# A change to a kernel

A Trainium2 kernel in raw Bass. Each change is traced through the code before it is run; then its result is given, and at the end why.

## The inputs

From the reference program:

~~~python
D_MODEL = 1024
BATCH = 1
SEQ = 2048
DEPTH = 1
EXPAND = 2
D_MIX = EXPAND * D_MODEL
D_CONV = D_MIX // 2
D_GMLP = D_MIX - D_CONV
CONV_GROUPS = 8
CONV_GROUP_DIM = D_CONV // CONV_GROUPS
GMLP_HEADS = 8
GMLP_HEAD_DIM = D_GMLP // GMLP_HEADS
CONV_WIDTH = 31
CONV_HALF = CONV_WIDTH // 2
CHUNK = 128
EPS = 1e-6
D_IN = 3 * D_CONV + 3 * D_GMLP
SPLITS = (D_CONV, 2 * D_CONV, 3 * D_CONV, 3 * D_CONV + D_GMLP, 3 * D_CONV + 2 * D_GMLP)
_first_inputs = first_inputs
_narrow_inputs = first_inputs
D_MIX_2 = D_MODEL
HYENA_WIDTH = D_MIX_2 // 2
POOL_WIDTH = D_MIX_2 - HYENA_WIDTH
HYENA_ORDER = 2
N_DIRECTIONS = 2
SHORT_CONV = 3
FILTER_EMB = 33
FILTER_BANDS = (FILTER_EMB - 1) // 2
FILTER_HIDDEN = 64
FAST_DECAY_PCT = 0.3
SLOW_DECAY_PCT = 1.5
DECAY_TARGET = 1e-2
POOL_WINDOWS = (2, 4, 8, 16)
POOL_GROUP = POOL_WIDTH // len(POOL_WINDOWS)
HYENA_IN = (HYENA_ORDER + 1) * HYENA_WIDTH
PROJ_WIDTH = HYENA_IN + HYENA_WIDTH + 2 * POOL_WIDTH
GRID_W = 64
ATT_HEADS = 8
def setup_inputs(seed=0):
    out = dict(first_inputs(seed))
    for name, value in second_inputs(seed + 1).items():
        if name != "x":
            out[name + "_2"] = value
    for name, value in third_inputs(seed + 2).items():
        if name != "x":
            out[name + "_3"] = value
    return out
def setup_inputs(seed=0):
    import zlib
    import numpy as np
    out = dict(_drawn_inputs(seed))
    spreads = {}
    factors = {'b_out_3': 8.0}
    for name, (base, spread) in spreads.items():
        noise = np.random.default_rng([zlib.crc32(name.encode()), seed]).standard_normal(out[name].shape)
        drawn = base * np.exp(spread * noise) if base else spread * noise
        out[name] = __import__('jax').numpy.asarray(drawn.astype(out[name].dtype))
    for name, factor in factors.items():
        out[name] = (out[name] * factor).astype(out[name].dtype)
    return out
~~~

## The kernel

This version passes the check below. Parts that the changes do not touch are left out, as marked.

~~~python
import math
from contextlib import ExitStack
import numpy as np
import concourse.bass as bass
from concourse import mybir
F32 = mybir.dt.float32
F32R = mybir.dt.float32r
ACT = mybir.ActivationFunctionType
ALU = mybir.AluOpType
AXX = mybir.AxisListType.X
S_LEN = 2048
D = 1024
# ... lines 13 to 20 left out
    def up(self, ev):
        self.n[0] += self.step
        if self.c.counting:
            assert ev not in self.at, ev
            self.at[ev] = self.n[0]
        assert self.at[ev] == self.n[0], ev
        return self.sem, self.step
# ... lines 28 to 34 left out
    def wait_ge(self, sem, value):
        return self
    def then_inc(self, sem, value):
        return self
# ... lines 39 to 45 left out
        self.c, self.banks = c, banks
        self.restart()
        self.bank, self.before = {}, {}
# ... lines 49 to 53 left out
        self.before[key] = self.held.get(b)
# ... lines 55 to 61 left out
    c.nc, c.A, c.counting = nc, A, True
# ... lines 63 to 70 left out
    def dsig(name, on=None):
        return sig(name, on, 16)
    c.sig, c.dsig = sig, dsig
# ... lines 74 to 78 left out
    c.banks = Banks(c, c.P)
# ... lines 80 to 113 left out
    c.by_act, c.by_dve = sig("bank_read_by_act"), sig("bank_read_by_dve")
# ... lines 115 to 123 left out
    return c.by_act[key] if key in c.by_act.at else c.by_dve[key]
def take_bank(e, c, key, banks=None):
    banks = banks or c.banks
    p = banks.take(key)
    before = banks.before[key]
# ... lines 129 to 134 left out
class Stream:
    def __init__(self, c, blk, off, ring, tiles, ahead):
        self.c, self.blk, self.ring, self.tiles = c, blk, ring, tiles
        self.raw = c.view(f"wraw_{blk}", off, 2, 1024)
        self.H = c.view(f"wsplit_{blk}", off + 2048, ring, 2048, r=True)
# ... lines 140 to 156 left out
    def high(self, e, n):
        c = self.c
        e.wait_ge(*c.w_raw[n % 2][self.blk, n])
        e.activation(self.H[:, n % self.ring, 0:1024], self.raw[:, n % 2, :], ACT.Copy).then_inc(*c.w_hi.up((self.blk, n)))
    def low(self, e, n):
        c = self.c
        e.wait_ge(*c.w_hi[self.blk, n])
        e.tensor_tensor(self.H[:, n % self.ring, 1024:2048], self.raw[:, n % 2, :], self.H[:, n % self.ring, 0:1024],
                        ALU.subtract).then_inc(*c.w_lo.up((self.blk, n)))
    def cols(self, e, p, n, tb, pieces=range(8)):
        c, s = self.c, n % self.ring
        for k in pieces:
            wh, wl = self.H[:, s, k * 128:(k + 1) * 128], self.H[:, s, 1024 + k * 128:1024 + (k + 1) * 128]
# ... lines 170 to 173 left out
    def rows(self, e, out, n, i):
        c, s = self.c, n % self.ring
        tb, j = i // 4, (i % 4) * 128
        for k in range(8):
            hh, hl = c.HH[tb][:, k, j:j + 128], c.HL[tb][:, k, j:j + 128]
            wh = self.H[:, s:s + 2, k * 128:(k + 1) * 128]
            wl = self.H[:, s:s + 2, 1024 + k * 128:1024 + (k + 1) * 128]
# ... lines 181 to 184 left out
def out_half(e, c, p, KT, yh, yl, WO, h, before=None):
    for k in range(KT):
# ... lines 187 to 191 left out
        t = e.matmul(p[:, :], yl(k), wh, start=False, stop=k == KT - 1)
# ... lines 193 to 197 left out
def transform_constants():
# ... lines 199 to 228 left out
    for b in range(32):
        for q in range(2):
            j = 2 * b + q
            re, im = slice(64 * q, 64 * q + 32), slice(64 * q + 32, 64 * q + 64)
            if j:
                th = TWO_PI * ((n2 * (j + 128 * k2)) % 4096) / 4096
                cs, sn = np.cos(th), np.sin(th)
                wx[re, b, 0, q], wx[im, b, 0, q] = cs, sn
                wx[re, b, 1, q], wx[im, b, 1, q] = -sn, cs
                wi[0, q, :, b, q, 0, :], wi[1, q, :, b, q, 0, :] = cs.T, -sn.T
                wi[0, q, :, b, q, 1, :], wi[1, q, :, b, q, 1, :] = sn.T, cs.T
# ... lines 240 to 260 left out
    L = S_LEN
# ... lines 262 to 275 left out
    k["k_dec"] = np.concatenate([dec[tf.T], dec[tb.T]], 0)
# ... lines 277 to 324 left out
def b1_layout(c):
    L = c.b1 = K()
    R0, R2, view, take = c.R0, c.R2, c.view, c.take
    param_cols(c)
    L.ss, L.rstd = view("b1_ss", take(16), 16), view("b1_rstd", take(16), 16)
    L.ms, L.cs = view("b1_ms", take(16), 16), view("b1_cs", take(8), 8)
    L.rows = [view(f"b1_x{i}", R0 + 16384 + i * 1024, 1024) for i in range(16)]
    L.wa = view("w_ada", R0, 4, 8, 512)
    L.xt = [view(f"x_t{tb}", o, 8, 512) for tb, o in enumerate((R2 + 10240, R2 + 14336, R0 + 16384, R0 + 24576))]
    L.wg = [view(f"w_gate{q}", R2 + 1024 * q, 8, 128) for q in range(2)]
# ... lines 335 to 337 left out
    L.W = Stream(c, 1, R2, 4, tiles, lambda n: 2 if n > 40 and n % 2 else 1)
    L.srow = view("ada_row", R2 + 8192, 2048)
    L.grow, L.brow = view("gate_row_sb", R2 + 10240, 1024), view("gate_bias", R2 + 11264, 1024)
    L.tmp = view("ht_tmp", R2 + 6144, 4, 512)
    L.junk = view("b1_junk", R2 + 6144, 1024)
    L.praw = view("par_raw", R2 + 8192, 4, 128)
    o = R2 + 10240
    L.AP = [view("conv_in0", o, 2080), view("conv_in1", o + 2080, 2080)]
    L.CV = view("conv_acc", o + 4160, 2048)
    L.sgt = view("b1_sig", o + 6208, 2, 512)
    L.ost = view("b1_ost", o + 7232, 2, 512)
    L.bst = view("v_stats", take(384), 16, 24)
    L.mv, L.rs = view("v_mv", take(32), 16, 2), view("v_rs", take(16), 16)
    L.s2 = view("x1_ss", take(32), 2, 16)
    L.WO = view("wo1", R0, 16, 2048, r=True)
    L.woraw = view("wo1_raw", R2 + 12288, 4, 1024)
    L.LD = view("o1_ld", R2, 4, 1024)
    L.BT, L.wsT = view("sg_bias", R2 + 4096, 8, 128), view("w_s_t", R2 + 5120, 8, 128)
    L.fg, L.gate = view("final_g", R2 + 6144, 1024), view("gate_b", R2 + 7168, 1024)
    p = [R2 + 8192, R2 + 12288]
    L.yh = [view(f"o1_yh{q}", p[q], 2, 1024, r=True) for q in range(2)]
    L.yl = [view(f"o1_yl{q}", p[q] + 2048, 2, 1024, r=True) for q in range(2)]
    L.sq = [view(f"o1_sq{q}", p[q] + 1024, 1024) for q in range(2)]
    L.red = [view(f"o1_red{q}", p[q] + 3072, 256) for q in range(2)]
    L.mu = [view(f"o1_mu{q}", p[q] + 3328, 128) for q in range(2)]
    L.rsd = [view(f"o1_rsd{q}", p[q] + 3456, 128) for q in range(2)]
    L.X, L.CB = view("o1_x", R2 + 16384, 1024), [L.LD[:, 0, :], view("o1_conv", R2 + 17408, 1024)]
    L.T = [view(f"o1_t{q}", p[q], 1024) for q in range(2)] * 8
    L.T[15] = L.CB[1]
    L.sq0 = view("o1_sq_first", p[0] + 2048, 1024)
    L.GR = c.nc.dram_tensor("gate_row", (1024,), F32, kind="Internal").ap()
    L.VR = c.nc.dram_tensor("v_rows", (S_LEN, D), F32, kind="Internal").ap()
    L.slots, n = [], 0
# ... lines 371 to 385 left out
    L.conv, jobs = {}, []
    for at, s in enumerate(L.slots):
        many = {"glu": 4, "a": 4, "gate": 4, "bg": 2, "u": 2, "v": 6, "conv": 62}.get(s[0], 0)
        L.conv[at], jobs = jobs[:many], jobs[many:]
        if s[0] == "conv":
            jobs = [(s[1], h, j) for h in range(2) for j in range(31)]
    L.conv_rest = jobs
    L.ostr, L.sgr, L.sg_user = {}, {}, {}
# ... lines 394 to 401 left out
    L.ost_at = {n: s for s, n in L.ostr.items()}
    sig, dsig = c.sig, c.dsig
    L.par_zero, L.par_ld, L.par_tr = sig("par_zero"), dsig("par_ld"), sig("par_turned")
    L.x_ld = [dsig(f"x_ld{q}") for q in range(4)]
    L.ost_out = [dsig(f"b1_out{q}", L.x_ld[q]) for q in range(2)]
    L.wa_ld = [dsig(f"w_ada_ld{q}") for q in range(2)]
    L.brow_ld = dsig("gate_bias_ld")
    L.stat, L.scaled = sig("b1_row_stats"), sig("b1_rows_scaled")
    L.ada, L.ms_done = sig("ada_done"), sig("ada_shift_scale")
    L.gate_st = dsig("gate_row_st")
    L.pads = sig("conv_pads")
    L.conv_step = sig("conv_step")
    L.cv_out = [dsig(f"conv_out{h}") for h in range(2)]
    L.ws_ld = [dsig(f"w_scale_ld{q}", s) for q, s in enumerate(L.wa_ld + [L.brow_ld, L.gate_st])]
    L.bn = sig("v_stats_done")
    L.wo_ld = [dsig(f"wo_ld{r}") for r in range(4)]
    L.wo_hi, L.wo_lo_dve, L.wo_lo_pool = sig("wo_hi"), sig("wo_lo_dve"), sig("wo_lo_pool")
    c.wo_ld, c.wo_hi, c.wo_lo_dve, c.wo_lo_pool = L.wo_ld, L.wo_hi, L.wo_lo_dve, L.wo_lo_pool
    L.mv_done, L.o_ld, L.c_ld = sig("v_mean_var"), [dsig(f"o1_ld{q}") for q in range(4)], dsig("o1_const_ld")
    L.o_act, L.o_dve, L.o_pool, L.o_pe = sig("o1_act"), sig("o1_dve"), sig("o1_pool"), sig("o1_pe")
    L.x_in = [dsig(f"x_in{q}", s) for q, s in enumerate(L.cv_out + L.o_ld[2:4])]
    L.cv_ld = [L.o_ld[0], dsig("o1_conv_ld", L.brow_ld)]
    L.xin, L.x1_st = dsig("o1_x_ld"), dsig("x1_st")
def b1_sp(e, c):
    L, A = c.b1, c.A
# ... lines 427 to 475 left out
    L = c.b1
# ... lines 477 to 484 left out
    L = c.b1
# ... lines 486 to 491 left out
    L = c.b1
    e.dma_start(L.CB[i % 2].rearrange("p (k t) -> p k t", k=8), by_channels(c.Y[0:8], i)).then_inc(*L.cv_ld[i % 2].up(("conv", i)))
def b1_gate_load(e, c, i):
    L = c.b1
    e.dma_start(L.LD[:, 1, :].rearrange("p (k t) -> p k t", k=8), by_channels(c.GD[0:8], i)).then_inc(*L.o_ld[1].up(i))
def b1_v_load(e, c, i):
    L = c.b1
    e.dma_start(L.LD[:, 2, :], L.VR[i * 128:(i + 1) * 128, :]).then_inc(*L.o_ld[2].up(i))
def b1_u_load(e, c, i):
    L = c.b1
    e.dma_start(L.LD[:, 3, :].rearrange("p (k t) -> p k t", k=8), by_channels(c.Y[8:16], i)).then_inc(*L.o_ld[3].up(i))
def b1_out_sp(e, c):
    L = c.b1
# ... lines 505 to 507 left out
    for i in range(16):
        if i < 15:
# ... lines 510 to 513 left out
            if i == 14:
                c.b2.W.load(e, 0)
# ... lines 516 to 519 left out
        if i == 15:
            e.wait_ge(*L.o_dve["l0", 15])
            c.b2.W.load(e, 1)
# ... lines 523 to 536 left out
    L = c.b1
    return [c.proj[1, 46, ("v", 14)], c.w_lo[1, 47], c.by_act["v", 46, 3, 14], L.bn[3, 14, 1], L.cv_out[0][7], L.cv_out[1][7],
            L.ost_out[0].end(), L.ost_out[1].end(), L.wo_lo_dve[1, 10], L.wo_lo_pool[1, 11]]
def b1_act(e, c):
    L, A, col = c.b1, c.A, c.col
# ... lines 542 to 557 left out
    def factors(h):
        e.wait_ge(*L.stat["sq", 8 * h + 7])
        hs = slice(8 * h, 8 * h + 8)
# ... lines 561 to 570 left out
    e.activation(L.cs, col("c"), ACT.Silu).then_inc(*L.stat.up("cs"))
# ... lines 572 to 640 left out
    L = c.b1
    if r >= 2:
        e.wait_ge(*L.ost_out[r % 2][1, r - 2])
        before = L.ost_at[r - 2]
# ... lines 645 to 647 left out
    L = c.b1
# ... lines 649 to 651 left out
    L, A = c.b1, c.A
# ... lines 653 to 669 left out
    L, q = c.b1, i % 2
# ... lines 671 to 680 left out
    L, q = c.b1, i % 2
# ... lines 682 to 691 left out
def b1_out_act(e, c):
    L, A = c.b1, c.A
# ... lines 694 to 706 left out
        e.activation(T, L.X, ACT.Square, accum_out=s).then_inc(*L.o_act.up(("xsq", i)))
# ... lines 708 to 711 left out
        e.activation(T, L.X, ACT.Square, accum_out=L.s2[:, 1, i:i + 1]).then_inc(*L.o_act.up(("x1sq", i)))
# ... lines 713 to 720 left out
    for i in range(16):
        if i < 15:
            b1_squares(e, c, i + 1)
        else:
            e.wait_ge(*L.o_pool["l1", 15])
            c.b2.W.high(e, 0)
# ... lines 727 to 734 left out
    c.b2.W.high(e, 1)
# ... lines 736 to 738 left out
def b1_dve(e, c):
    L, col = c.b1, c.col
# ... lines 741 to 800 left out
    for at, s in enumerate(L.slots):
# ... lines 802 to 817 left out
        elif s[0] == "v":
            kind, n, g, i = s
            r = L.ostr[s]
            if (g == 2 and i) or (g == 3 and i == 0):
                q = (i // 2 if g == 2 else 8) - 1
                qs = slice(128 * q, 128 * q + 128)
# ... lines 824 to 837 left out
def b1_wo_low(e, c, k, done):
    L = c.b1
    e.wait_ge(*L.wo_hi[1, k])
    e.tensor_tensor(L.WO[:, k, 1024:2048], L.woraw[:, k % 4, :], L.WO[:, k, 0:1024], ALU.subtract).then_inc(*done.up((1, k)))
def b1_first_dve(e, c, i):
    L = c.b1
# ... lines 844 to 847 left out
    elif i == 6:
        e.wait_ge(*L.c_ld["ws"])
        for g in range(2):
            e.wait_ge(*L.o_pe["sum", g])
            for j in range(4):
                h = 4 * g + j
                done = c.by_dve.up(("sum", g)) if j == 3 else L.o_dve.up(("bt", h))
                e.scalar_tensor_tensor(L.BT[:, h, :], c.banks["sum", g][:, j * 128:(j + 1) * 128], lbc[:, h:h + 1], L.BT[:, h, :],
                                       ALU.mult, ALU.add).then_inc(*done)
# ... lines 857 to 862 left out
    L, q = c.b1, i % 2
# ... lines 864 to 880 left out
def b1_norm_dve(e, c, i):
    L, q = c.b1, i % 2
# ... lines 883 to 895 left out
    for h in range(8):
        g, j = h // 4, h % 4
        done = c.by_dve.up(("sp", i, g)) if j == 3 else L.o_dve.up(("vb", i, h))
        e.scalar_tensor_tensor(vb[:, h * 128:(h + 1) * 128], c.banks["sp", i, g][:, j * 128:(j + 1) * 128], lgc[:, h:h + 1],
                               L.BT[:, h, :], ALU.mult, ALU.add).then_inc(*done)
# ... lines 901 to 908 left out
    L = c.b1
# ... lines 910 to 950 left out
def b1_pool(e, c):
    L = c.b1
# ... lines 953 to 984 left out
    for i in range(16):
# ... lines 986 to 988 left out
        else:
            for n in range(2):
                c.b2.W.low(e, n)
# ... lines 992 to 995 left out
    L = c.b1
# ... lines 997 to 1000 left out
def b1_pe(e, c):
    L = c.b1
# ... lines 1003 to 1008 left out
    e.wait_ge(*L.stat["cs"])
    def ada(n):
        p = take_bank(e, c, ("ada", n))
        e.wait_ge(*L.ws_ld[n][n])
        for k in range(8):
            t = e.matmul(p[0:1, :], L.cs[:, k:k + 1], L.wa[:, n, k, :], start=k == 0, stop=k == 7)
# ... lines 1015 to 1076 left out
def b1_last_out(e, c):
    L = c.b1
    yh, yl, WO = L.yh[1], L.yl[1], L.WO
    p = [take_bank(e, c, ("out", 1, 15, h)) for h in range(2)]
    for k in range(16):
# ... lines 1082 to 1088 left out
        ks = slice((k % 8) * 128, (k % 8) * 128 + 128)
# ... lines 1090 to 1098 left out
def b1_gate_row(e, c, q):
    L = c.b1
    p = take_bank(e, c, ("gate", q))
    e.wait_ge(*L.wa_ld[q % 2][q])
    for k in range(8):
        t = e.matmul(p[0:1, 0:128], L.cs[:, k:k + 1], L.wg[q % 2][:, k, :], start=k == 0, stop=k == 7)
    t.then_inc(*L.ada.up(("gate", q)))
def b1_first_pe(e, c, i):
    L = c.b1
# ... lines 1108 to 1123 left out
    L = c.b1
# ... lines 1125 to 1134 left out
def x1_load(e, c, i):
# ... lines 1136 to 1138 left out
    e.dma_start(c.b2.rows[:, i % 8, :], c.X1[i * 128:(i + 1) * 128, :]).then_inc(*c.row_ld[i % 8].up((2, i)))
def x1_scaled(e, c, i):
    L = c.b2
# ... lines 1142 to 1144 left out
def x1_turn(e, c, n):
    L, tb, k = c.b2, n // 8, n % 8
# ... lines 1147 to 1161 left out
def b2_layout(c):
    L = c.b2 = K()
    R0, R2, view, sig, dsig = c.R0, c.R2, c.view, c.sig, c.dsig
# ... lines 1165 to 1167 left out
    L.W = Stream(c, 2, R2, 3, [(w_in, q * 128) for q in cols], lambda n: 1)
    o = R2 + 8192
    L.rows = view("b2_rows", o, 8, 1024)
# ... lines 1171 to 1175 left out
    L.WF, L.Z, L.H = view("mlp_w", o + 8256, 3, 128), view("mlp_z", o + 8640, 512), view("mlp_h", o + 9152, 512)
# ... lines 1177 to 1210 left out
    B = c.b1
# ... lines 1212 to 1232 left out
def o2_signals(c):
    L, B, H = c.b2, c.b1, c.hy
    dsig = c.dsig
    L.wo_ld = [dsig(f"wo2_ld{k}", s) for k, s in enumerate(c.wo_ld + B.o_ld)]
    L.u_ld, L.z_ld, L.yp_ld = dsig("y2_u_ld", H.u_ld[0]), [dsig(f"y2_z_ld{r}", H.a_ld[r]) for r in range(2)], [dsig(f"y2_p_ld{r}", H.a_ld[2 + r]) for r in range(2)]
    L.pg_ld, L.x_ld = dsig("post_g_ld", H.dec_ld[1]), [dsig("o2_x_ld0", B.xin), dsig("o2_x_ld1", H.dec_ld[0])]
    L.x2_st = [dsig(f"x2_st{r}", H.b_ld[r]) for r in range(2)]
# ... lines 1240 to 1243 left out
def mlp_loads(c):
    L, A = c.b2, c.A
# ... lines 1246 to 1253 left out
def b2_sp(e, c):
    L, A = c.b2, c.A
# ... lines 1256 to 1302 left out
def b2_act(e, c):
    L, B = c.b2, c.b1
    for s in L.slots:
# ... lines 1306 to 1345 left out
        elif s[0] == "mlp":
# ... lines 1347 to 1350 left out
            e.activation(L.H, L.V, ACT.Sin).then_inc(*L.mlp_act.up(s[1]))
            if layer == 2:
                e.wait_ge(*L.mlp_act[s[1]])
                e.dma_start(L.GG[:, m * 512:(m + 1) * 512], L.H).then_inc(*L.g_st.up(m))
# ... lines 1355 to 1363 left out
def b2_dve(e, c):
    L = c.b2
# ... lines 1366 to 1446 left out
def b2_pool(e, c):
    L = c.b2
# ... lines 1449 to 1466 left out
def b2_pe(e, c):
    L = c.b2
# ... lines 1469 to 1472 left out
    for s in L.slots:
# ... lines 1474 to 1487 left out
        elif s[0] == "mlp":
# ... lines 1489 to 1493 left out
            e.wait_ge(*(L.mlp_act[u - 1] if layer else L.z_ld0[u // 3]))
            e.matmul(p[:, :], L.WF[0:kk, layer, :], (L.H if layer else L.Z)[0:kk, :], start=True, stop=True).then_inc(*L.mlp_pe.up(u))
        elif s[0] == "turn":
            n = s[1]
            if n == 11:
                hy_filter(e, c, 0)
            tv = L.TT.rearrange("p (n j) -> p n j", j=16)
            for jg in range(4):
                p = take_bank(e, c, ("turn", n, jg))
                e.wait_ge(*L.taps[n, 2])
                for jj in range(4):
                    t = e.transpose(p[:, jj * 128:(jj + 1) * 128], tv[:, :, 4 * jg + jj], c.ident)
                t.then_inc(*L.turned.up((n, jg) if jg < 3 else n))
JOBS = [(0, 0), (0, 1), (1, 0), (1, 1), (0, 2), (0, 3), (1, 2), (1, 3)]
def hy_layout(c):
    L = c.hy = K()
    view, sig, dsig = c.view, c.sig, c.dsig
    o = [c.R0]
    def al(n):
        o[0] += n
        return o[0] - n
    L.G = view("hy_g", al(2048), 32, 64)
    L.KT, L.AK = view("hy_kt", al(4096), 32, 128), view("hy_ak", al(4096), 32, 128)
    L.KR, L.KI = view("hy_kr", al(4096), 32, 128), view("hy_ki", al(4096), 32, 128)
    L.AD, L.DD, L.T2 = view("hy_ad", al(4096), 32, 128), view("hy_dd", al(4096), 32, 128), view("hy_t2", al(4096), 32, 128)
    L.WX, L.WI = view("hy_wx", al(6144), 32, 192), view("hy_wi", al(4096), 32, 128)
    L.WP, L.DEC = view("hy_wp", al(1024), 2, 512), [view(f"hy_dec{q}", al(512), 512) for q in range(2)]
    L.U, L.GT = view("hy_u", al(4096), 2, 2048), view("hy_gate", al(2048), 2048)
    al(64)
    L.WK, L.WA, L.WAI = view("hy_wk", al(128), 128), view("hy_wa", al(256), 2, 128), view("hy_wai", al(256), 2, 128)
    L.dr, L.sg = view("hy_d", al(256), 2, 128), view("hy_sign", al(1), 1)
    L.DEC += [view(f"hy_dec{2 + q}", al(512), 512) for q in range(2)]
    L.SH = [c.nc.dram_tensor(f"sh{i}", (32, 128, 128), F32, kind="Internal").ap() for i in range(3)]
    L.gen_ld, L.ld, L.wx_ld, L.wi_ld = dsig("hy_gen_ld", c.b2.m_ld), dsig("hy_const_ld", c.b1.wa_ld[0]), dsig("hy_big_ld"), dsig("hy_wi_ld", c.b1.c_ld)
    L.dr_ld, L.dec_ld, L.dr_add = dsig("hy_d_ld"), [dsig(f"hy_dec_ld{r}") for r in range(2)] + [dsig("hy_dec_ld2", c.b1.cv_out[1]), dsig("hy_dec_ld3", c.b1.wa_ld[1])], sig("hy_d_added")
    B = c.b1
# ... lines 1530 to 1535 stand in the diff
def flat(v):
    return v.rearrange("p a b -> p (a b)")
def hy_phases(f):
    f("kgen", 0)
    f("da", 0)
    f("kspec", 0)
    f("kgen", 1)
    for i in range(8):
        f("db", i)
        if i < 7:
            f("da", i + 1)
        f("binv", i)
        if i < 7:
            f("kspec", i + 1)
        if i < 6:
            f("kgen", i + 2)
            f("ainv", i)
    f("ainv", 6)
    f("ainv", 7)
def hy_first_loads(e, c, tb):
    L, A, P = c.hy, c.A, c.b2
    if tb == 0:
        e.wait_ge(*P.g_st[3])
        for n, (dst, src) in enumerate([(L.WK, A["k_wk"]), (flat(L.WA), A["k_wa"]), (flat(L.WAI), A["k_wai"]), (L.sg, A["k_sg"])]):
            e.dma_start(dst, src).then_inc(*L.ld.up(n))
    elif tb == 1:
        e.wait_ge(*P.taps[10, 2])
        for h in range(2):
            e.dma_start(L.WP[64 * h:64 * h + 64, :, :], A["filt_w_out_2"][0].rearrange("k (o d n) -> k o d n", o=2, d=2)[:, :, h, :]) \
                .then_inc(*L.gen_ld.up(("wp", h)))
        hy_dec_load(e, c, 0, range(4))
        e.wait_ge(*c.proj[2, 23, 0])
        e.dma_start(flat(L.G[:, :, :]), P.GG).then_inc(*L.gen_ld.up("g"))
def hy_u_load(e, c, i):
    L = c.hy
    if i >= 2:
        e.wait_ge(*L.y_st[JOBS[i - 2][1] % 2][i - 2])
    e.dma_start(L.U[:, i % 2, :], c.GD[8 + JOBS[i][1]]).then_inc(*L.u_ld[i % 2].up(i))
def hy_dec_load(e, c, i, groups):
    L, A = c.hy, c.A
# ... lines 1576 to 1583 stand in the diff
    L = c.hy
    od, ch = JOBS[i]
    if i >= 2:
        e.wait_ge(*L.dr_add[i - 2])
    e.dma_start(L.dr[0:1, i % 2, :], c.A["hyena_d_2"][0, od:od + 1, ch * 128:(ch + 1) * 128]).then_inc(*L.dr_ld.up(i))
def hy_big_load(e, c, inverse):
    L, A = c.hy, c.A
    if not inverse:
        e.wait_ge(*c.proj[2, 23, 3])
        e.wait_ge(*c.w_lo[2, 23])
        e.dma_start(flat(L.WX[:, :, :]), A["k_wx"]).then_inc(*L.wx_ld.up(0))
    else:
        e.dma_start(flat(L.WI[:, :, :]), A["k_wi"]).then_inc(*L.wi_ld.up(0))
def hy_sp(e, c):
    L, A = c.hy, c.A
    def u_load(i):
# ... lines 1600 to 1605 stand in the diff
        for g in range(4):
            e.dma_start(L.KT[:, 8 * g:8 * g + 8, :], L.SH[0][8 * g:8 * g + 8, :, :].rearrange("b q n -> q b n")) \
                .then_inc(*L.k_ld[g].up(i))
    def d_load(i):
        if i:
            e.wait_ge(*L.pe["binv", i - 1, 7])
        e.wait_ge(*L.a_st[i, 3])
        for g in range(4):
            e.dma_start(L.DD[:, 8 * g:8 * g + 8, :], L.SH[1][8 * g:8 * g + 8, :, :].rearrange("b q n -> q b n")) \
                .then_inc(*L.a_ld[g].up(i))
# ... lines 1616 to 1627 stand in the diff
            e.wait_ge(*c.b2.st_out[11])
        e.dma_start(L.GT[:, :], c.GD[8 + 4 * (od + 1) + ch]).then_inc(*L.g_ld.up(i))
        if i < 6:
# ... lines 1631 to 1649 stand in the diff
        hy_d_row(e, c, i)
# ... lines 1651 to 1663 stand in the diff
        if name == "kgen":
            ak_free(i, "kgen")
            for g in range(8):
                e.wait_ge(*L.pe["wk", i, g])
                e.activation(flat(L.AK[:, 4 * g:4 * g + 4, :]), c.banks["wk", i, g][:, :], ACT.Copy).then_inc(*c.by_act.up(("wk", i, g)))
            rows = L.SH[0].rearrange("b q n -> (b q) n").rearrange("(p m) n -> p m n", m=32)
            if i:
                for g in range(4):
                    e.wait_ge(*L.k_ld[g][i - 1])
            for g in range(4):
                e.wait_ge(*c.by_act["wk", i, 2 * g + 1])
                e.dma_start(rows[:, 8 * g:8 * g + 8, :], L.AK[:, 8 * g:8 * g + 8, :]).then_inc(*L.k_st.up((i, g)))
            if i == 0:
                hy_big_load(e, c, True)
            if i < 7:
                d_row(i + 1)
        elif name == "da":
            if i:
                e.wait_ge(*L.a_st[i - 1, 3])
            for e_ in range(2):
                for jg in (1, 3):
                    n2 = 16 * e_ + 4 * jg
                    e.wait_ge(*L.pe["da", i, e_, jg])
                    e.activation(flat(L.AD[:, n2:n2 + 4, :]), c.banks["da", i, e_, jg][:, :], ACT.Copy).then_inc(*c.by_act.up(("da", i, e_, jg)))
            rows = L.SH[1].rearrange("b q n -> (b q) n").rearrange("(p m) n -> p m n", m=32)
            if i:
                for g in range(4):
                    e.wait_ge(*L.a_ld[g][i - 1])
            for g in range(4):
                e_, jg = g // 2, 2 * (g % 2)
                e.wait_ge(*c.by_dve["da", i, e_, jg])
                e.wait_ge(*c.by_act["da", i, e_, jg + 1])
                e.dma_start(rows[:, 8 * g:8 * g + 8, :], L.AD[:, 8 * g:8 * g + 8, :]).then_inc(*L.a_st.up((i, g)))
        elif name == "kspec":
            for g in range(1, 8, 2):
                e.wait_ge(*L.pe["ks", i, g])
                if i:
                    e.wait_ge(*L.prod[i - 1, g])
                p, ks = c.banks["ks", i, g], slice(4 * g, 4 * g + 4)
                for h in range(2):
                    hs = slice(64 * h, 64 * h + 64)
                    e.activation(flat(L.KR[hs, ks, :]), p[0:64, :], ACT.Copy).then_inc(*L.kr.up((i, g, "re", h)))
                    done = c.by_act.up(("ks", i, g)) if h else L.kr.up((i, g, "im", h))
                    e.activation(flat(L.KI[hs, ks, :]), p[64:128, :], ACT.Copy).then_inc(*done)
        elif name == "binv":
            ak_free(i, "binv")
            for g in range(8):
                e.wait_ge(*L.pe["binv", i, g])
                e.activation(flat(L.AK[:, 4 * g:4 * g + 4, :]), c.banks["bi", i, g][:, :], ACT.Copy).then_inc(*c.by_act.up(("bi", i, g)))
# ... lines 1713 to 1721 stand in the diff
    hy_phases(phase)
def hy_dve(e, c):
    L = c.hy
    def phase(name, i):
        od, ch = JOBS[i]
        if name == "kgen":
            if i:
# ... lines 1729 to 1737 stand in the diff
                    e.wait_ge(*L.dr_ld[i])
                    e.tensor_tensor(L.KT[0:1, 0, :], L.KT[0:1, 0, :], L.dr[0:1, i % 2, :], ALU.add).then_inc(*L.dr_add.up(i))
# ... lines 1740 to 1745 stand in the diff
                    e.wait_ge(*L.pe["da", i, e_, jg])
                    e.tensor_copy(flat(L.AD[:, n2:n2 + 4, :]), c.banks["da", i, e_, jg][:, :]).then_inc(*c.by_dve.up(("da", i, e_, jg)))
        elif name == "kspec":
            for g in range(0, 8, 2):
                e.wait_ge(*L.pe["ks", i, g])
                if i:
                    e.wait_ge(*L.prod[i - 1, g])
                p, ks = c.banks["ks", i, g], slice(4 * g, 4 * g + 4)
                for h in range(2):
                    hs = slice(64 * h, 64 * h + 64)
                    e.tensor_copy(flat(L.KR[hs, ks, :]), p[0:64, :]).then_inc(*L.kfix.up((i, g, "re", h)))
                    done = c.by_dve.up(("ks", i, g)) if h else L.kfix.up((i, g, "im", h))
                    e.tensor_copy(flat(L.KI[hs, ks, :]), p[64:128, :]).then_inc(*done)
            e.wait_ge(*c.by_dve["ks", i, 6])
            e.tensor_copy(L.KR[64:65, 0, :], L.KI[64:65, 0, :]).then_inc(*L.kfix.up((i, 0)))
            e.wait_ge(*L.kfix[i, 0])
            e.memset(L.KI[64:65, 0, :], 0.0).then_inc(*L.kfix.up((i, 1)))
            e.memset(L.KI[0:1, 0, :], 0.0).then_inc(*L.kfix.up((i, 2)))
        elif name == "db":
            e.wait_ge(*L.kfix[i, 2])
            for g in range(8):
                kr, ki = flat(L.KR[:, 4 * g:4 * g + 4, :]), flat(L.KI[:, 4 * g:4 * g + 4, :])
                if g % 2:
                    e.wait_ge(*c.by_act["ks", i, g])
                e.wait_ge(*L.pe["db", i, g])
                e.tensor_tensor(kr, c.banks["db1", i, g][:, :], kr, ALU.mult).then_inc(*c.by_dve.up(("db1", i, g)))
                e.scalar_tensor_tensor(ki, c.banks["db2", i, g][:, :], L.sg[:, 0:1], ki, ALU.mult, ALU.mult).then_inc(*c.by_dve.up(("db2", i, g)))
        elif name == "ainv":
            if i == 7:
                o2_weights_low(e, c)
            e.wait_ge(*L.g_ld[i])
            if od == 0:
                e.wait_ge(*L.pe["da", i, 1, 3])
            for jg in range(4):
                js = slice(jg * 512, (jg + 1) * 512)
                e.wait_ge(*L.pe["ainv", i, jg])
                e.tensor_tensor(L.U[:, i % 2, js], c.banks["ai", i, jg][:, :], L.GT[:, js], ALU.mult).then_inc(*c.by_dve.up(("ai", i, jg)))
    hy_phases(phase)
def hy_pool(e, c):
    L = c.hy
    def phase(name, i):
        if name == "db":
            for g in range(8):
                e.wait_ge(*c.by_dve["db2", i, g])
                e.tensor_tensor(flat(L.DD[:, 4 * g:4 * g + 4, :]), flat(L.KR[:, 4 * g:4 * g + 4, :]), flat(L.KI[:, 4 * g:4 * g + 4, :]),
                                ALU.add).then_inc(*L.prod.up((i, g)))
    hy_phases(phase)
def hy_filter(e, c, i):
    L = c.hy
    od, ch = JOBS[i]
    cs = slice(ch * 128, (ch + 1) * 128)
    e.wait_ge(*L.gen_ld.end())
    for g in range(8):
        p = take_bank(e, c, ("kg", i, g))
        for j in range(4):
            for h in range(2):
                rr = slice(64 * h, 64 * h + 64)
                t = e.matmul(p[rr, j * 128:(j + 1) * 128], L.G[rr, 4 * g + j, :], L.WP[rr, od, cs], start=True, stop=True)
        t.then_inc(*L.pe.up(("kg", i, g)))
def hy_pe(e, c):
    L = c.hy
    def phase(name, i):
        od, ch = JOBS[i]
        cs = slice(ch * 128, (ch + 1) * 128)
        if name == "kgen":
            if i:
                hy_filter(e, c, i)
            else:
                e.wait_ge(*L.ld.end())
            for g in range(8):
                p = take_bank(e, c, ("wk", i, g))
                e.wait_ge(*(c.by_dve["kg", i, g] if g else L.dr_add[i]))
                e.matmul(p[:, :], L.WK, flat(L.KT[:, 4 * g:4 * g + 4, :]), start=True, stop=True).then_inc(*L.pe.up(("wk", i, g)))
        elif name == "kspec":
            for g in range(8):
# ... lines 1821 to 1824 left out
                for j in range(4):
                    t = e.matmul(p[:, j * 128:(j + 1) * 128], L.WX[:, 4 * g + j, 0:128], L.KT[:, 4 * g + j, :], start=True, stop=True)
# ... lines 1827 to 1837 left out
        elif name == "db":
            for g in range(8):
# ... lines 1840 to 1842 left out
                for j in range(4):
                    bk, ps = 4 * g + j, slice(j * 128, (j + 1) * 128)
                    e.matmul(p1[:, ps], L.WX[:, bk, 0:128], L.DD[:, bk, :], start=True, stop=True)
                    t = e.matmul(p2[:, ps], L.WX[:, bk, 64:192], L.DD[:, bk, :], start=True, stop=True)
                t.then_inc(*L.pe.up(("db", i, g)))
        elif name == "binv":
            for g in range(8):
                p = take_bank(e, c, ("bi", i, g))
                e.wait_ge(*L.prod[i, g])
                if i == 0 and g == 0:
                    e.wait_ge(*L.wi_ld[0])
                for j in range(4):
                    bk = 4 * g + j
                    t = e.matmul(p[:, j * 128:(j + 1) * 128], L.WI[:, bk, :], L.DD[:, bk, :], start=True, stop=True)
                t.then_inc(*L.pe.up(("binv", i, g)))
        elif name == "ainv":
            for g in range(4):
                e.wait_ge(*L.b_ld[g][i])
            for jg in range(4):
                p = take_bank(e, c, ("ai", i, jg))
                for e_ in range(2):
                    n2 = 16 * e_ + 4 * jg
                    t = e.matmul(p[:, :], L.WAI[:, e_, :], flat(L.T2[:, n2:n2 + 4, :]), start=e_ == 0, stop=e_ == 1)
                t.then_inc(*L.pe.up(("ainv", i, jg)))
    hy_phases(phase)
def o2_weights(e, c, k):
    L = c.b2
    e.dma_start(L.woraw[k][:, 1024:2048], c.A["w_out_2"][0][k * 128:(k + 1) * 128, :]).then_inc(*L.wo_ld[k].up(k))
def o2_early_loads(e, c):
    L, H = c.b2, c.hy
    e.wait_ge(*H.pe["ks", 7, 7])
    for k in range(3):
        o2_weights(e, c, k)
    e.wait_ge(*H.a_st[7, 3])
    for q in range(2):
        e.wait_ge(*H.y_st[q].end())
        e.dma_start(L.UT[0][:, q, :], c.GD[4 + q]).then_inc(*L.u_ld.up(q))
def o2_more_loads(e, c):
    L, H = c.b2, c.hy
# ... lines 1882 to 1887 stand in the diff
    for q in range(2):
        e.dma_start(L.ZT[0][:, q, :], c.GD[q]).then_inc(*L.z_ld[0].up(q))
def o2_weights_low(e, c):
    L = c.b2
    for k in range(8):
        e.wait_ge(*c.wo_hi[2, k])
        e.scalar_tensor_tensor(L.WO[k][:, 1024:2048], L.woraw[k][:, 1024:2048], o2_gain(c, k), L.WO[k][:, 0:1024], ALU.mult, ALU.subtract) \
            .then_inc(*c.wo_lo_dve.up((2, k)))
def o2_gain(c, k):
    return c.col(("norm_h_g_2", "norm_p_g_2")[k // 4])[:, k % 4:k % 4 + 1]
def tile_rows(X, i):
    return X.rearrange("(n j) d -> j n d", j=16)[i]
# ... lines 1900 to 1906 stand in the diff
    for q in range(2):
        e.dma_start(L.ZT[1][:, q, :], c.GD[2 + q]).then_inc(*L.z_ld[1].up(q))
    e.wait_ge(*c.by_dve["ai", 7, 3])
    e.dma_start(L.pg, A["post_norm_g_2"][0, :].partition_broadcast(128)).then_inc(*L.pg_ld.up(0))
    def x_ld(i):
        if i >= 2:
            e.wait_ge(*L.x2_st[i % 2][i - 2])
        e.dma_start(L.X[:, i % 2, :], tile_rows(c.X1, i)).then_inc(*L.x_ld[i % 2].up(i))
    for i in range(2):
        x_ld(i)
    for i in range(16):
        e.wait_ge(*L.o_pool[i])
        e.dma_start(tile_rows(c.X2, i), L.X[:, i % 2, :]).then_inc(*L.x2_st[i % 2].up(i))
        if i + 2 < 16:
            x_ld(i + 2)
        if i == 13:
            e.wait_ge(*L.o_pe["turn", 15])
            e.wait_ge(*c.by_dve["turn2", 15])
            for n in range(2):
                w3_load(e, c, n)
def o2_act(e, c):
    L = c.b2
    for k in range(8):
        e.wait_ge(*L.wo_ld[k][k])
        e.activation(L.WO[k][:, 0:1024], L.woraw[k][:, 1024:2048], ACT.Copy, scale=o2_gain(c, k)).then_inc(*c.wo_hi.up((2, k)))
    def pooled(i, part):
        b = i % 2
        if part == "hi":
            if i < 1:
                for r in range(2):
                    e.wait_ge(*L.yp_ld[r][1])
                e.wait_ge(*c.by_dve["ai", 7, 3])
            if i >= 2:
                e.wait_ge(*L.o_pe[i - 2, 1])
        elif i:
            e.wait_ge(*L.o_dve["sum", i - 1])
        for r in range(2):
            y = L.YP[r].rearrange("p k (n j) -> p j k n", j=16)[:, i, :, :]
            hs = slice(512 + 256 * r, 768 + 256 * r)
# ... lines 1946 to 1990 left out
def o2_dve(e, c):
    L = c.b2
    def gate(i):
# ... lines 1994 to 1997 left out
        for r in range(2):
            e.wait_ge(*L.z_ld[r][1])
            z = L.ZT[r].rearrange("p q (n j) -> p j q n", j=16)[:, i, :, :]
            hs = slice(256 * r, 256 * r + 256)
# ... lines 2002 to 2005 left out
    def low_pooled(i):
        b = i % 2
        for r in range(2):
            y = L.YP[r].rearrange("p k (n j) -> p j k n", j=16)[:, i, :, :]
            hs = slice(512 + 256 * r, 768 + 256 * r)
# ... lines 2011 to 2022 left out
    def both(i, h):
        st, hs = L.st[:, i % 2, :], slice(512 * h, 512 * h + 512)
# ... lines 2025 to 2069 left out
def o2_pool(e, c):
    L = c.b2
# ... lines 2072 to 2079 left out
def o2_pe(e, c):
    L = c.b2
# ... lines 2082 to 2095 left out
    for i in range(16):
# ... lines 2097 to 2100 left out
        for h in range(2):
            pair = take_bank(e, c, ("out2", i, h), L.hb)
            for g in range(2):
                p = pair[g]
                for k in range(4 * g, 4 * g + 4):
# ... lines 2106 to 2108 left out
                    ks = slice(k * 128, (k + 1) * 128)
# ... lines 2110 to 2117 left out
def b2_done(c):
    L = c.b2
# ... lines 2120 to 2122 left out
def b3_layout(c):
# ... lines 2124 to 2154 left out
    L.AK, L.rows2 = view("att_k", o, 2, 16, 64), view("x2_rows_sb2", o, 2, 1024)
# ... lines 2156 to 2166 left out
    def dram(name, *shape):
        return c.nc.dram_tensor(name, shape, F32, kind="Internal").ap()
# ... lines 2169 to 2177 left out
    H, B1, B2 = c.hy, c.b1, c.b2
    L.w_ld, L.row_ld = [dsig(f"w3_ld{i}") for i in range(4)], [dsig(f"x2_ld{i}") for i in range(2)]
    L.hi, L.lo, L.done = sig("w3_hi"), sig("w3_lo"), sig("b3_projected")
# ... lines 2181 to 2189 left out
    L.vis_ld, L.v_ld = [dsig(f"att_ld{i}", H.b_ld[i]) for i in range(2)], [dsig(f"att_v_ld{i}", H.k_ld[i]) for i in range(2)]
    L.sg_ld, L.y_st = [dsig(f"att_gate_ld{i}", H.b_ld[2 + i]) for i in range(2)], [dsig(f"att_y_st{i}", H.dec_ld[i]) for i in range(2)]
    L.a_pe, L.a_act, L.a_dve, L.b_pe, L.b_dve = sig("att_pe"), sig("att_act"), sig("att_dve"), sig("bias_flipped"), sig("bias_masked")
    L.ch_ld = [dsig(f"chain_ld{i}", s) for i, s in enumerate(L.ost_st + [L.row_ld[1]] + H.a_ld + H.u_ld)]
    L.ry_st = [dsig(f"rec_y_st{i}", s) for i, s in enumerate(H.k_ld[2:4] + [H.g_ld, c.ost_out[3]])]
# ... lines 2195 to 2200 left out
def b3_order(L):
# ... lines 2202 to 2264 left out
    for n in range(144):
        u = slots[last[n]][0]
        L.last_unit[n] = u
        if n >= 4:
            after(last[n - 4], "ld", n)
# ... lines 2270 to 2364 left out
    rank = {"split": 0, "log": 1, "div": 2, "el": 3, "sg": 4, "att_o": 1.5,
            "ld": 0, "val": 1, "turn": 2, "qk": 3, "bias": 4, "out": 0.3, "state": 0.4, "prod": 3.5, "y_ld": 7, "ch_o": 8, "sq": 8.2, "o_root": 8.4, "chain": 9, "o_sum": 9.5, "o": 10, "o_end": 11, "y_split": 12, "o_norm": 13, "fin": 19, "o_st": 24, "x_ld": 25, "ch_ld": 26, "values": 27}
# ... lines 2367 to 2387 left out
def w3_load(e, c, n):
    L = c.b3
    if n >= 4:
        e.wait_ge(*L.done[L.last_unit[n - 4]])
# ... lines 2392 to 2410 left out
def levels(L, n):
    tb, hd, d, h_ = L.units[n]
    s, out = n % 2, []
    for B, X in ((128, L.X[0]), (64, L.X[1]), (32, L.X[2])):
        h = B // 2
        qs, ks = (slice(h, B), slice(0, h)) if d == 0 else (slice(0, h), slice(h, B))
# ... lines 2417 to 2422 left out
def inputs_of(L, n):
    tb, hd, d, h = L.units[n]
    sl = slice(256 * h, 256 * h + 256)
# ... lines 2426 to 2428 left out
def step_bias(L, m):
# ... lines 2430 to 2432 left out
    return slice(o, o + 128 * len(gs)), gs
def b3_sp(e, c):
# ... lines 2435 to 2441 left out
    def put(u):
        n, tb, kind, i = u[1:5]
        r = L.ostr[u]
        ost, sem, sl = L.OST[:, r % 3, :], L.ost_st[r % 3], slice(tb * 512, (tb + 1) * 512)
# ... lines 2446 to 2456 left out
    def visit(v):
# ... lines 2458 to 2472 left out
        e.dma_start(L.AK[:, s, 0:4 * ng, :], c.GD[4 + pr][:, 256 * g0:256 * (g1 + 1)].rearrange("p (r x) -> p r x", x=64)).then_inc(*L.vis_ld[s].up((v, "k")))
# ... lines 2474 to 2479 left out
    def visit_values(v, g):
        pr, groups, g0, g1 = L.visits[v]
        s, cs = v % 2, slice(pr * 128, (pr + 1) * 128)
        for t in (0, 2):
            stored((g // 2, "v", pr // 2, t))
        for j in range(4):
            src = c.VA[256 * g:256 * (g + 1), cs].rearrange("(r x) n -> r x n", x=64)[:, COL0[j]:COL0[j] + 32, :]
# ... lines 2487 to 2497 left out
    def bias_st(pr):
# ... lines 2499 to 2501 left out
        e.dma_start(L.BD[0, pr], flat(L.V[:, pr % 2, 0:9, :])).then_inc(*L.bd_st[pr % 2].up((pr, 1)))
# ... lines 2503 to 2512 left out
    e.dma_start(flat(L.win[:, :, :]), A["k_win"]).then_inc(*L.c_ld.up("win"))
# ... lines 2514 to 2518 left out
    for s in L.order:
        k = s[0]
        if k == "ld":
# ... lines 2522 to 2564 left out
        elif k == "wo":
            if s[1] == 0:
                e.wait_ge(*L.done[L.last_unit[143]])
# ... lines 2568 to 2570 left out
        elif k == "ch_ld":
            n = s[1]
            tb, hd = chain_unit(n)
            sl, b = slice(512 * tb, 512 * tb + 512), chain_buffer(n)
# ... lines 2575 to 2635 left out
def b3_act(e, c):
# ... lines 2637 to 2643 left out
    def unit(u):
        n, tb, kind, i = u[1:5]
        if kind == "f":
            hd, d = i
            e.wait_ge(*L.done[u])
# ... lines 2649 to 2651 left out
        elif kind in ("rg", "ag"):
            r, b = L.ostr[u], {"rg": 32, "ag": 12}[kind] + i
            e.wait_ge(*L.done[u])
# ... lines 2655 to 2681 left out
    for s in L.order:
# ... lines 2683 to 2685 left out
        elif k == "turn_x":
            i = s[1]
            for g in range(2):
                e.wait_ge(*L.tr[i, g])
                if i >= 4 and i % 4 == 0 and g == 0:
                    e.wait_ge(*L.done[L.last_unit[36 * (i // 4) - 1]])
# ... lines 2692 to 2772 left out
def b3_dve(e, c):
# ... lines 2774 to 2795 left out
    def unit(u):
# ... lines 2797 to 2806 left out
        elif kind == "rq":
            e.wait_ge(*L.done[u])
# ... lines 2809 to 2811 left out
        elif kind in ("aq", "ak"):
            r = L.ostr[u]
            e.wait_ge(*L.done[u])
# ... lines 2815 to 2819 left out
            else:
                for a in range(2):
                    sl = slice(256 * a, 256 * a + 256)
                    done = c.by_dve.up(u) if a else L.a_dve.up(("aq", tb, i))
                    e.tensor_scalar(o[:, sl].rearrange("p (j r q) -> p r j q", j=4, r=4), p[:, sl].rearrange("p (r j q) -> p r j q", j=4, r=4), b, None, ALU.add) \
                        .then_inc(*done)
        elif kind in ("i", "v"):
            t = u[5]
            e.wait_ge(*L.done[u])
# ... lines 2829 to 2870 left out
    def state(n):
        tb, hd, d, h = L.units[n]
        e.wait_ge(*L.r_pe[n, "kv"])
        for j in range(2):
# ... lines 2875 to 2877 left out
            done = c.by_dve.up(("kv", n)) if j else L.r_dve.up((n, "s"))
            if at == 0:
                e.tensor_copy(to, u).then_inc(*done)
            else:
# ... lines 2882 to 2885 left out
                e.scalar_tensor_tensor(to, now, L.dec[:, n % 4, j:j + 1], u, ALU.mult, ALU.add).then_inc(*done)
    def bias(pr):
# ... lines 2888 to 2890 left out
        for pat in range(3):
# ... lines 2892 to 2895 left out
            e.tensor_tensor(flat(L.V[:, pr % 2, 0:9, :]).rearrange("p (t i x) -> p t i x", t=3, x=32)[:, pat, :, :], bt[:, pat, :, :],
                            L.rwin.unsqueeze(2).to_broadcast([128, 12, 32]), ALU.add).then_inc(*L.b_dve.up((pr, pat)))
    for s in L.order:
        k = s[0]
        if k == "turn_x":
            i = s[1]
            for g in range(2):
                e.wait_ge(*L.h_hi[i, g])
                ts = slice(128 * (i % 4), 128 * (i % 4) + 128)
# ... lines 2905 to 2993 left out
        elif k == "o_sum":
            i, h = s[1:]
            X, sl = L.XO[:, i % 3, :], slice(512 * h, 512 * h + 512)
# ... lines 2997 to 3074 left out
def b3_pe(e, c):
# ... lines 3076 to 3083 left out
    def unit(u):
# ... lines 3085 to 3095 left out
        else:
            e.wait_ge(*L.lo[n + 1])
            for i in range(2):
                ts, out = slice(128 * (u[5] + i), 128 * (u[5] + i) + 128), p[:, 256 * i:256 * i + 256]
# ... lines 3100 to 3104 left out
        t.then_inc(*L.done.up(u))
    def products(n):
# ... lines 3107 to 3125 left out
        for j in range(2):
            ps = slice(j * 128, (j + 1) * 128)
# ... lines 3128 to 3131 left out
        for j in range(2):
            ps = slice(j * 128, (j + 1) * 128)
# ... lines 3134 to 3145 left out
    def outputs(n):
# ... lines 3147 to 3156 left out
        for j in range(2):
            at, ps, js = 4 * tb + 2 * h + j, slice((2 * h + j) * 128, (2 * h + j + 1) * 128), slice(j * 128, (j + 1) * 128)
# ... lines 3159 to 3181 left out
    for s in L.order:
# ... lines 3183 to 3200 left out
        elif k == "qk":
# ... lines 3202 to 3208 left out
            e.matmul(p[:, 0:128 * len(gs)], L.QB[v % 2][:, 4 * (a - groups[0]) + j, :],
                     L.AK[:, v % 2, 4 * (gs[0] - g0):4 * (gs[-1] - g0 + 1), COL0[j]:COL0[j] + 32], start=True, stop=True).then_inc(*L.a_pe.up(("qk", m)))
# ... lines 3211 to 3219 left out
        elif k == "chain":
# ... lines 3221 to 3226 left out
            for m in range(4):
                ps = slice((3 - m) * 128, (4 - m) * 128)
# ... lines 3229 to 3345 left out
~~~

## The check

Each version is built for the chip and then run in the instruction-level simulator with its race detector on. The run must end, and the outputs must be finite and agree with the reference within bounds. A version can fail by a data race, a semaphore race, a deadlock, NaN or inf, wrong values, a read of memory that it has not written, or a refusal by the build. The simulator fills memory that was never written with NaN and refuses most reads of bytes that still belong to an earlier tile. The race detector takes semaphore waits and drains, with what follows from them, as order. Queue order serves between TensorE's matmuls and transposes, except in the row-tile case below; on another engine it does not order a compute instruction's write after an earlier compute instruction's read, whatever the distance. It also counts as data races, when nothing orders them, two engines on one PSUM bank and 32-partition quadrant, reads included; two matmuls from different row tiles of one tiling mode into one bank and quadrant; and two Pool instructions in which different Q7 cores both read or both write the same 16 partitions, the cores being counted from each operand's start partition. A wait on an engine's compute instruction covers its earlier compute instructions. Most reads of SBUF or PSUM bytes last written under another tensor's name are refused, padding included.

## Change 1, to the kernel above

~~~diff
--- before.py
+++ after.py
@@ -1530,6 +1530,8 @@
     L.k_st, L.k_ld = dsig("k_shuffle_st", B.x_ld[0]), [dsig(f"k_shuffle_ld{g}", B.o_ld[g]) for g in range(4)]
     L.a_st, L.a_ld = dsig("a_shuffle_st", B.x_ld[1]), [dsig(f"a_shuffle_ld{g}") for g in range(4)]
     L.b_st, L.b_ld = dsig("b_shuffle_st", B.x_ld[2]), [dsig(f"b_shuffle_ld{g}") for g in range(4)]
+    L.b_st2 = dsig("b_shuffle_st_sp", L.ld)
+    L.dec2_ld = dsig("hy_dec_high_ld", L.gen_ld)
     L.kfix = sig("k_fixed")
     L.u_ld, L.g_ld, L.y_st = [dsig(f"hy_u_ld{r}") for r in range(2)], dsig("hy_gate_ld"), [dsig("hy_y_st0", B.x_ld[3]), dsig("hy_y_st1", B.x1_st)]
     L.pe, L.kr, L.prod = sig("hy_pe"), sig("hy_k_copies"), sig("hy_product")
@@ -1576,8 +1578,8 @@
     cs = slice(JOBS[i][1] * 128, (JOBS[i][1] + 1) * 128)
     for g in groups:
         n = 8 * i + g
-        if n >= 4:
-            e.wait_ge(*c.by_dve["kg", (n - 4) // 8, (n - 4) % 8])
+        if i or g >= 4:
+            e.wait_ge(*c.by_dve["kg", max(i - 1, 0), g - 4 if not i else g + 4 if i == 1 else g])
         e.dma_start(L.DEC[n % 4].rearrange("p (a b) -> p a b", b=128), A["k_dec"][:, 4 * g:4 * g + 4, cs]) \
             .then_inc(*L.dec_ld[n % 4].up(n))
 def hy_d_row(e, c, i):
@@ -1600,6 +1602,17 @@
         hy_u_load(e, c, i)
     def dec_load(i, groups):
         hy_dec_load(e, c, i, groups)
+    def dec_high_load(i):
+        e.wait_ge(*L.a_st[i - 1, 3])
+        cs = slice(JOBS[i][1] * 128, (JOBS[i][1] + 1) * 128)
+        e.dma_start(L.AD[:, 16:32, :], A["k_dec"][:, 16:32, cs]).then_inc(*L.dec2_ld.up(i))
+    def b_store(i):
+        if i:
+            for g in range(4):
+                e.wait_ge(*L.b_ld[g][i - 1])
+        for g in range(2, 4):
+            e.wait_ge(*c.by_act["bi", i, 2 * g + 1])
+            hy_b_store(e, c, i, g, L.b_st2)
     def k_load(i):
         e.wait_ge(*L.pe["wk", i, 7])
         e.wait_ge(*L.k_st[i, 3])
@@ -1616,12 +1629,15 @@
     u_load(1)
     k_load(0)
     d_load(0)
-    dec_load(1, range(8))
+    dec_load(1, range(4))
+    dec_high_load(1)
     k_load(1)
     for i in range(8):
         od, ch = JOBS[i]
         if i == 7:
             o2_more_loads(e, c)
+            b_store(7)
+            o2_last_loads(e, c)
         if i:
             e.wait_ge(*c.by_dve["ai", i - 1, 3])
         else:
@@ -1631,19 +1647,28 @@
             dec_load(i + 2, range(4))
         if 1 <= i < 7 and JOBS[i + 1][0] == 0:
             u_load(i + 1)
+        if i < 6:
+            dec_high_load(i + 2)
         if i < 7:
+            b_store(i)
             d_load(i + 1)
         if i:
             e.wait_ge(*L.pe["ainv", i - 1, 3])
-        e.wait_ge(*L.b_st[i, 3])
+        hy_b_stored(e, c, i)
         rows = L.SH[2].rearrange("b q n -> (b q) n").rearrange("(p m) n -> p m n", m=32)
         for g in range(4):
             e.dma_start(L.T2[:, 8 * g:8 * g + 8, :], rows[:, 8 * g:8 * g + 8, :]).then_inc(*L.b_ld[g].up(i))
         if i < 6:
-            dec_load(i + 2, range(4, 8))
             k_load(i + 2)
         if i == 6:
             o2_early_loads(e, c)
+def hy_b_store(e, c, i, g, done):
+    L = c.hy
+    e.dma_start(L.SH[2][8 * g:8 * g + 8, :, :].rearrange("b q n -> q b n"), L.AK[:, 8 * g:8 * g + 8, :]).then_inc(*done.up((i, g)))
+def hy_b_stored(e, c, i):
+    L = c.hy
+    e.wait_ge(*L.b_st[i, 1])
+    e.wait_ge(*L.b_st2[i, 3])
 def hy_act(e, c):
     L, A = c.hy, c.A
     def d_row(i):
@@ -1651,13 +1676,13 @@
     def ak_free(i, name):
         if name == "kgen":
             if i >= 2:
-                e.wait_ge(*L.b_st[i - 2, 3])
+                hy_b_stored(e, c, i - 2)
             elif i == 1:
                 e.wait_ge(*L.k_st[0, 3])
         else:
             e.wait_ge(*L.k_st[min(i + 1, 7), 3])
             if i == 7:
-                e.wait_ge(*L.b_st[6, 3])
+                hy_b_stored(e, c, 6)
     def phase(name, i):
         od, ch = JOBS[i]
         cs = slice(ch * 128, (ch + 1) * 128)
@@ -1713,9 +1738,9 @@
             if i:
                 for g in range(4):
                     e.wait_ge(*L.b_ld[g][i - 1])
-            for g in range(4):
+            for g in range(2):
                 e.wait_ge(*c.by_act["bi", i, 2 * g + 1])
-                e.dma_start(L.SH[2][8 * g:8 * g + 8, :, :].rearrange("b q n -> q b n"), L.AK[:, 8 * g:8 * g + 8, :]).then_inc(*L.b_st.up((i, g)))
+                hy_b_store(e, c, i, g, L.b_st)
         elif name == "ainv" and od == 1 and ch < 2:
             e.wait_ge(*c.by_dve["ai", i, 3])
             e.dma_start(c.GD[4 + ch], L.U[:, i % 2, :]).then_inc(*L.y_st[ch % 2].up(i))
@@ -1729,9 +1754,10 @@
                 e.wait_ge(*L.pe["ks", i - 1, 7])
             for g in range(8):
                 n = 8 * i + g
-                e.wait_ge(*L.dec_ld[n % 4][n])
+                e.wait_ge(*(L.dec2_ld[i] if i and g >= 4 else L.dec_ld[n % 4][n]))
+                decay = flat(L.AD[:, 4 * g:4 * g + 4, :]) if i and g >= 4 else L.DEC[n % 4]
                 e.wait_ge(*L.pe["kg", i, g])
-                e.tensor_tensor(flat(L.KT[:, 4 * g:4 * g + 4, :]), c.banks["kg", i, g][:, :], L.DEC[n % 4], ALU.mult) \
+                e.tensor_tensor(flat(L.KT[:, 4 * g:4 * g + 4, :]), c.banks["kg", i, g][:, :], decay, ALU.mult) \
                     .then_inc(*c.by_dve.up(("kg", i, g)))
                 if g == 0:
                     e.wait_ge(*c.by_dve["kg", i, 0])
@@ -1740,6 +1766,7 @@
         elif name == "da":
             if i:
                 e.wait_ge(*L.a_st[i - 1, 3])
+                e.wait_ge(*c.by_dve["kg", i, 7])
             for e_ in range(2):
                 for jg in (0, 2):
                     n2 = 16 * e_ + 4 * jg
@@ -1882,6 +1909,8 @@
     e.wait_ge(*H.pe["db", 7, 7])
     for k in range(3, 6):
         o2_weights(e, c, k)
+def o2_last_loads(e, c):
+    L, H = c.b2, c.hy
     e.wait_ge(*H.prod[7, 7])
     for k in range(6, 8):
         o2_weights(e, c, k)
@@ -1900,7 +1929,7 @@
 def o2_sp(e, c):
     L, H, A = c.b2, c.hy, c.A
     e.wait_ge(*H.pe["binv", 7, 7])
-    e.wait_ge(*H.b_st[7, 3])
+    hy_b_stored(e, c, 7)
     for r in range(2):
         for q in range(2):
             e.dma_start(L.YP[r][:, q, :], c.Y[4 + 2 * r + q]).then_inc(*L.yp_ld[r].up(q))
~~~

### Trace

1. Hunks in order.
 - Signals: `L.b_st2` on the semaphore of `L.ld`, `L.dec2_ld` on that of `L.gen_ld`.
 - `hy_dec_load`: new index of the `by_dve["kg", ...]` wait.
 - `hy_sp`: new `dec_high_load` (DMA into `AD[:, 16:32, :]`) and `b_store` (groups 2, 3 of `AK` to `SH[2]`).
 - `hy_sp` loop: lower decay only, `dec_high_load(i + 2)`, `b_store(i)`, `hy_b_stored`; the upper `dec_load` goes.
 - `hy_act`: stores groups 0, 1 only; `ak_free` waits on both stores.
 - `hy_dve`: for i >= 1 and g >= 4 the decay comes from `AD`; `da` waits on `by_dve["kg", i, 7]`.
 - `o2_more_loads` is split; `o2_sp` waits on both stores.

2. Shared counters. `up` adds to `self.n[0]` and stores a value per event. Could `L.gen_ld.end()` now include the `dec2_ld` counts and hang PE? `L.ost_out[0].end()` stands in the list that closes the first block's projections, and `ost_out[0]` shares `x_ld[0]`, which `k_st` raises only in the hyena part. So `end()` must be the last value of the name itself, or the passing kernel would hang. The body of `end` is left out, but that use decides it.

3. Count order. Values follow the order of tracing. `hy_first_loads` raises `dec_ld` for n = 0..3 and `gen_ld`, `ld`; `hy_sp` raises later `dec_ld` values on the same counters. Tracing therefore puts first loads before `hy_sp`, and `dec2_ld` and `b_st2` come after `gen_ld` and `ld` in count as in time.

4. DEC slots. For i = 0, g = 4..7 waits on kg(0, g-4). For i = 1, g = 0..3, n = 8+g, slot g, last reader kg(0, g+4): the expression gives `g + 4`. For i = 2, slot g was last read by kg(1, g): given. For i = 7 it is kg(6, g). DVE waits on `dec_ld[n % 4][n]` only for loaded n. Each slot matches its last reader.

5. AD as decay, writing side. `dec_high_load(1)` waits on `a_st[0, 3]`; the four stores share that semaphore and 3 is the last, so the full count means all reads of `AD` from da 0 have ended. Those stores waited on `by_dve` and `by_act` of da 0, so earlier writes are ordered too. In trip i = 3, `dec_high_load(5)` waits on `a_st[4, 3]`, and da 4 precedes kgen 5 in `hy_phases`. Last trip i = 5: load 7 after da 6.

6. AD, reading and rewriting. DVE kg(i, 4..7) waits on `dec2_ld[i]` and reads rows 16..31 by `4 * g`, matching k_dec 16:32. Then da i overwrites. DVE writes after `c.by_dve["kg", i, 7]`, which covers its earlier reads. Does ACT, which writes n2 = 20 and 28, have an order? In kgen i it waits on `pe["wk", i, 7]`, whose matmul waits on `by_dve["kg", i, 7]`; ACT runs kgen i before da i. That chain orders it. Shapes are [128, 512] fp32 on both SBUF and PSUM inputs; DVE takes one PSUM tensor here.

7. Can a wait on the gen semaphore be met by wrong increments? PE waits on `gen_ld.end()` in every `hy_filter(i)`, while `dec2_ld(1)` may rise beside filter 1. The load is issued after `a_st[0, 3]`, which follows PE da 0, which follows filter 0 and its wait on the full gen count. So the required total has landed before any `dec2_ld` increment, and later filter waits are met already by the same increments. An increment beyond a met threshold is what any producer running ahead does. This stays the least certain place, but no wrong increment can release the wait.

8. `dec2_ld` among itself: load i+1 follows `a_st[i, 3]`, after DVE da i, after DVE's wait on `dec2_ld[i]`. One load in flight. `b_st2` on the ld semaphore: PE waited on `L.ld.end()` in kgen 0, long before binv 0. Both stores of one i share a semaphore and are waited on by the value of the last, the full sum.

9. The split store. SP waits on all four `b_ld[g][i - 1]`, then `by_act["bi", i, 5]` and `[.., 7]`, then reads AK 16:32. `hy_b_stored` waits on b_st (i,1) and b_st2 (i,3). T2 loads follow it. ACT reuses AK in kgen i+2 after `hy_b_stored(i)`; binv 7 after `hy_b_stored(6)`. kgen 7 covers i = 5, before binv 6. The next increments of either semaphore need bi(i+1), later than ACT's wait, or `b_ld[i]`, later than SP's.

10. Could SP's new waits close a cycle? Trip i waits first on ai(i-1). `dec_high_load(i+2)` needs da i+1: its U comes from `u_load(i+1)`, issued just above, or ainv i-1; its ACT store needs `a_ld[g][i]`, issued in trip i-1. PE db i uses that same load. ACT kgen i+1 needs b_stored(i-1) and `k_ld[i]`, both issued earlier. `b_store(i)` needs binv i, which needs `prod[i]` and `k_st[i+1]`, issued by ACT in kgen i+1. Kgen i+2 finds its decays issued before `k_load(i+2)`. No back edge.

11. Trip 7: `o2_more_loads` waits on db 7; `b_store(7)` needs binv 7, which on ACT needs b_stored(6) and `b_ld[6]`, both issued in trip 6. `hy_phases` puts binv 7 before ainv 6, so the following wait on ai(6, 3) is consistent. `o2_last_loads` keeps `H.prod[7, 7]` before weights 6, 7 and ZT and only comes later.

12. Removed block: upper `dec_load(i + 2)` waited on kg(i+2, 0..3); the next call, `k_load`, waits on `pe["wk", i + 2, 7]`, which implies them. No remaining printed line uses `b_st[i, 3]`; left-out lines cannot be checked.

13. Weighing: no fault was followed to a failure. The riskiest access is the DMA into `AD[:, 16:32, :]`, closed by `e.wait_ge(*L.a_st[i - 1, 3])` before it and by the new `kg` wait after it. The shared gen semaphore is the remaining doubt. The forecast is that the version passes.

Verdict before the run: it passes the check (chance of passing: 77 in 100).

### Result

The version passed the check. It also gave the right result on a Trainium2 chip.

## Why change 1 passed

A near version deadlocked:

~~~text
DeadlockException: Deadlock detected!
simulate(): machine quiescent with 25 timeline(s) still parked — deadlock:
  core 0 I-12625: parked on SemWait { wait: SyncWait { sync_type: semaphore, id: 190, ant_name: Some("hy_u_ld0"), wait_mode: sem_ge_imm, wait_value: Some(32), wait_reg: None }, receive_overhead_ns: 12 }
  core 0 I-25925: parked on SemWait { wait: SyncWait { sync_type: semaphore, id: 129, ant_name: Some("x_ld1"), wait_mode: sem_ge_imm, wait_value: Some(1088), wait_reg: None }, receive_overhead_ns: 0 }
[cut]
~~~

From that version to this one:

~~~diff
--- before.py
+++ after.py
@@ -1646,7 +1646,8 @@
         if i < 6:
             dec_load(i + 2, range(4))
-            dec_high_load(i + 2)
         if 1 <= i < 7 and JOBS[i + 1][0] == 0:
             u_load(i + 1)
+        if i < 6:
+            dec_high_load(i + 2)
         if i < 7:
             b_store(i)
~~~

The place closest to a cycle is SP's trip i = 3. `dec_high_load(i + 2)` is `dec_high_load(5)` there, and it begins with `e.wait_ge(*L.a_st[i - 1, 3])`, which is `a_st[4, 3]`. Those stores follow da 4. Job 4 is `(0, 2)`, so its U comes from `u_load(4)`, issued by the same SP queue in the same trip under `if 1 <= i < 7 and JOBS[i + 1][0] == 0:`. Trip 4 has the same pairing with job 5.

The order of the two calls keeps it live: `u_load(i + 1)` now stands before `dec_high_load(i + 2)`. The near version had them reversed, so SP waited for stores that needed a load still behind that wait.

The message fits. `hy_u_ld0` belongs to `u_ld[0]`. The load of U for job 0, whose call is in left-out lines, should bring it to 16, and `u_load(4)` to 32, the value awaited. `x_ld1` is the semaphore of `a_st`, as `dsig("a_shuffle_st", B.x_ld[1])` shows. The message names no engines, so the wait for 1088 is likely SP's at `a_st[4, 3]`. The consumer's wait on `u_ld` is in left-out lines.

The deciding rule comes from the code: a wait on one queue must not precede the only issue, on that queue, of what the wait depends on.

The trace in hindsight. Step 10 decided it: it asked about a cycle and closed it with "`u_load(i+1)`, issued just above", which is the line order the near version lacked. That wording holds for i = 3 and 4; for i = 0, `u_load(1)` stands before the loop. Step 13 ranked the DMA into AD as riskiest, while the near version failed through the cycle of step 10. Step 2 inferred the body of `end`, which is left out; the pass settles that its value did not block PE. Step 12 rested on unseen lines for other uses of `b_st[i, 3]`; the pass leaves no sign of one.

To carry over. When a load that waits on a later stage's stores is added to a DMA queue's loop, list everything that stage needs from the same queue and check that each is issued earlier, in the trips where the conditional loads run.
